# A change to a kernel

A Trainium2 kernel in raw Bass. Each change is traced through the code before it is run; then its result is given, and at the end why.

## The inputs

From the reference program:

~~~python
D_MODEL = 1024
BATCH = 1
SEQ = 256
DEPTH = 2
DEC_BATCH = 1
DEC_SEQ = 1024
PAST_LEN = 256
GRID_W = 64
N_EVEN = (DEPTH + 1) // 2
N_ODD = DEPTH // 2
A_WIDTH = D_MODEL // 2
A_GROUPS = 4
A_GROUP_DIM = A_WIDTH // A_GROUPS
CHUNK = 128
B_HEADS = 4
B_DK = (D_MODEL // 2) // B_HEADS
B_DV = (D_MODEL // 2) // B_HEADS
RET_CHUNK = 128
ROPE_BASE = 10000.0
ROPE_PAIRS_AXIS = B_DK // 4
POOL_WINDOWS = (2, 4, 8, 16)
POOL_GROUPS = len(POOL_WINDOWS)
POOL_DIM = D_MODEL // POOL_GROUPS
D_FF = 4 * D_MODEL
EPS = 1e-6
QK_W = B_HEADS * B_DK
V_W = B_HEADS * B_DV
IN_SPLITS = (A_WIDTH, 2 * A_WIDTH, 2 * A_WIDTH + QK_W, 2 * A_WIDTH + 2 * QK_W,
             2 * A_WIDTH + 2 * QK_W + V_W, 2 * A_WIDTH + 2 * QK_W + 2 * V_W)
IN_WIDTH = 2 * A_WIDTH + 2 * QK_W + 3 * V_W
OUT_WIDTH = A_WIDTH + V_W
kernel_name = "hybrid_gmlp_retention_pool_diffusion_step"
_drawn_inputs = setup_inputs
def setup_inputs(seed: int = 0) -> dict:
    key = jax.random.key(seed)
    ks = jax.random.split(key, 24)
    f32 = jnp.float32
    nrm = lambda k, shape, s: jax.random.normal(k, shape, f32) * s
    gammas = 1.0 - 2.0 ** (-5.0 - jnp.arange(B_HEADS, dtype=f32))
    decay_base = jnp.log(-jnp.log(gammas))
    return {
        "x_prompt": nrm(ks[0], (BATCH, SEQ, D_MODEL), 1.0),
        "x_sample": nrm(ks[1], (DEC_BATCH, DEC_SEQ, D_MODEL), 1.0),
        "state_ret": nrm(ks[2], (DEC_BATCH, N_EVEN, 2, B_HEADS, B_DK, B_DV), 0.5),
        "c": nrm(ks[3], (DEC_BATCH, D_MODEL), 1.0),
        "c_ctx": nrm(ks[4], (D_MODEL,), 1.0),
        "ada_w": nrm(ks[5], (DEPTH, D_MODEL, 6 * D_MODEL), 0.5 * D_MODEL ** -0.5),
        "ada_b": nrm(ks[6], (DEPTH, 6 * D_MODEL), 0.01),
        "norm_mix": 1.0 + nrm(ks[7], (DEPTH, D_MODEL), 0.05),
        "norm_mlp": 1.0 + nrm(ks[8], (DEPTH, D_MODEL), 0.05),
        "mlp_w1": nrm(ks[9], (DEPTH, D_MODEL, D_FF), D_MODEL ** -0.5),
        "mlp_w2": nrm(ks[10], (DEPTH, D_FF, D_MODEL), D_FF ** -0.5),
        "ev_w_in": nrm(ks[11], (N_EVEN, D_MODEL, IN_WIDTH), D_MODEL ** -0.5),
        "ev_w_s": nrm(ks[12], (N_EVEN, A_GROUPS, CHUNK, CHUNK), CHUNK ** -0.5),
        "ev_b_s": 1.0 + nrm(ks[13], (N_EVEN, A_GROUPS, CHUNK), 0.1),
        "ev_vnorm": 1.0 + nrm(ks[14], (N_EVEN, A_GROUPS, A_GROUP_DIM), 0.05),
        "ev_decay": decay_base[None, None, :] + nrm(ks[15], (N_EVEN, 2, B_HEADS), 0.1),
        "ev_w_out": nrm(ks[16], (N_EVEN, OUT_WIDTH, D_MODEL), OUT_WIDTH ** -0.5),
        "od_w_pool": nrm(ks[17], (N_ODD, POOL_GROUPS, POOL_DIM, POOL_DIM), POOL_DIM ** -0.5),
        "od_pool_scale": 1.0 + nrm(ks[18], (N_ODD, D_MODEL), 0.1),
        "final_norm": 1.0 + nrm(ks[19], (D_MODEL,), 0.05),
    }
def setup_inputs(seed=0):
    import zlib
    import numpy as np
    out = dict(_drawn_inputs(seed))
    spreads = {}
    factors = {'ev_b_s': 3.946,
     'ev_vnorm': 7.988,
     'state_ret': 2.749,
     'norm_mlp': 2.959,
     'od_pool_scale': 3.259}
    for name, (base, spread) in spreads.items():
        noise = np.random.default_rng([zlib.crc32(name.encode()), seed]).standard_normal(out[name].shape)
        drawn = base * np.exp(spread * noise) if base else spread * noise
        out[name] = __import__('jax').numpy.asarray(drawn.astype(out[name].dtype))
    for name, factor in factors.items():
        out[name] = (out[name] * factor).astype(out[name].dtype)
    return out
~~~

## The kernel

This version passes the check below. Parts that the changes do not touch are left out, as marked.

~~~python
import numpy as np
import concourse.bass as bass
from concourse import mybir
F32 = mybir.dt.float32
F32R = mybir.dt.float32r
ALU = mybir.AluOpType
ACT = mybir.ActivationFunctionType
P = 128
D = 1024
DT = D // P
SAMPLE, PROMPT = 1024, 256
T = SAMPLE + PROMPT
# ... lines 13 to 20 left out
NMOD = 6 * DT
# ... lines 22 to 25 left out
TB = [(0, 512, 1), (512, 512, 1), (1024, 256, 0)]
NTB = len(TB)
GRP = NTB * DT
# ... lines 29 to 35 left out
U_OUT = N_IN
N_OUT = D // UC
U_MLP = [U_OUT + N_OUT, U_OUT + N_OUT + 2 * NCH + 1]
U_ONE = U_MLP[1]
# ... lines 40 to 45 stand in the diff
ADA_L0 = NMOD - 2 * DT
ADA_OUT_TILES = [range(n, min(n + ADA_BATCH, ADA_L0)) for n in range(ADA_IN, ADA_L0, ADA_BATCH)]
ADA_OPS = 2 * DT
ADA_OUT_AT = {1: (0, 0), 2: (0, 1), 3: (0, 2), 4: (0, 3), 7: (1, 0), 8: (1, 1), 9: (1, 2), 10: (1, 3),
# ... lines 50 to 80 left out
HD = DT // 2
# ... lines 82 to 88 left out
FAST_BANK = [(2, 3, 6, 1, 4, 5, 2, 3)[d] if p == "prompt" else (6, 1)[d % 2] if p in (2, 3, 5) else 2 + d for p, d in FAST_SEQ]
FAST_TILE = [(2, d) if p == "prompt" else (GOES_TO[p][1], HD * GOES_TO[p][0] + d) for p, d in FAST_SEQ]
# ... lines 91 to 95 left out
def products(l, ch):
    if not isinstance(ch, int):
        return FAST_GRP * ch + (GRP - FAST_GRP) if len(FAST[l]) else GRP * ch
    return GRP * ch + (FAST_GRP - GRP) * sum(1 for c in FAST[l] if c < ch)
def halves(l, ch):
    if not isinstance(ch, int):
        return FAST_MID * ch + (PAIRS - FAST_MID) if len(FAST[l]) else PAIRS * ch
    return PAIRS * ch + (FAST_MID - PAIRS) * sum(1 for c in FAST[l] if c < ch)
# ... lines 104 to 111 left out
    return sum(1 for a in ADVANCE if a < s)
# ... lines 113 to 132 left out
SAME_TILE = {"1": ("2", 1), "2": ("1", 0), "pa": ("pa", 1), "pb": ("pb", 1), "6": ("3", 1), "5": ("7", 1), "7": ("5", 0),
# ... lines 134 to 154 left out
def after(eng, sem, n):
    if isinstance(n, int) and n <= 0:
        return
    eng.wait_ge(sem, n)
def build(nc, ctx, x_prompt, x_sample, state_ret, c, c_ctx, ada_w, ada_b, norm_mix, norm_mlp, mlp_w1, mlp_w2,
# ... lines 160 to 168 left out
    X = at("X", A_X, [P, DT, T])
# ... lines 170 to 180 left out
    rows = at("rows", A_R1 + 8, [P, P])
    ada_rows = at("ada_rows", A_R1 + 8.5, [P, P])
    mod_rows = at("mod_rows", A_E, [2, 2 * DT * P])
# ... lines 184 to 230 left out
    csm = small("csm", [P, P + 2 + 64])
    ident = csm[:, 0:P]
    edges = csm[:, P + 2:P + 66].rearrange("p (g s e) -> p g s e", g=4, s=2)
    vec = small("vec", [P, 68])
    adab = small("adab", [P, 2 * NMOD])
    sc2 = small("sc2", [P, DT, 2])
    mod = small("mod", [P, 2, NMOD, 2])
# ... lines 238 to 240 left out
    dec = small("dec", [P, 8])
    ned = small("ned", [P, 8])
    kd = small("kd", [P, 8])
    cd = small("cd", [P, 8])
# ... lines 245 to 280 left out
    bank = [pair[i // 2][:, 512 * (i % 2):512 * (i % 2 + 1)] for i in range(8)]
    ADA_BANK, WS_BANK = bank[7], bank[6]
# ... lines 283 to 293 left out
    wpool_v = od_w_pool[0].rearrange("g (k p) d -> p (g k) d", p=P)
    x_in = [x_sample[0, 0:512].rearrange("(n p) d -> p n d", p=P),
            x_sample[0, 512:1024].rearrange("(n p) d -> p n d", p=P),
            x_prompt[0].rearrange("(n p) d -> p n d", p=P)]
# ... lines 298 to 306 stand in the diff
    w_raw, w_hi, w_lo, a_raw, a_acc, a_mm = sem("w_raw"), sem("w_hi"), sem("w_lo"), sem("a_raw"), sem("a_acc"), sem("a_mm")
    sq_ok, sum_add, sum_mm, rms_ok, rstd_ok = sem("sq_ok"), sem("sum_add"), sem("sum_mm"), sem("rms_ok"), sem("rstd_ok")
    xn_ok, hs_ok, h_hi, h_lo = sem("xn_ok"), sem("hs_ok"), sem("h_hi"), sem("h_lo")
    in_mm, in_ev, ws_in, ws_mm, ws_ev = sem("in_mm"), sem("in_ev"), sem("ws_in"), sem("ws_mm"), sem("ws_ev")
    v_bn, v_stat, v_sd, v_rstd, v_norm = sem("v_bn"), sem("v_stat"), sem("v_sd"), sem("v_rstd"), sem("v_norm")
    sp_mm, t_ok, a_ok, a_hi, a_lo, a_spilled = (sem("sp_mm"), sem("t_ok"), sem("a_ok"), sem("a_hi"), sem("a_lo"),
                                                sem("a_spilled", 2))
    rope_in, swap_in, rot_s, rot_c, rot_ok, gate_out = (sem("rope_in"), sem("swap_in", 2), sem("rot_s"), sem("rot_c"),
                                                        sem("rot_ok"), sem("gate_out"))
    pos_in, tab_exp, tab_ok, state_in, zero_ok = sem("pos_in"), sem("tab_exp"), sem("tab_ok"), sem("state_in"), sem("zero_ok")
    s_out, s_back = sem("s_out", 2), sem("s_back", 2)
    kt_mm, kx_ok, kv_mm, s_ok, new_out = sem("kt_mm"), sem("kx_ok"), sem("kv_mm"), sem("s_ok"), sem("new_out")
    sc_mm, pt_ok, qd_ok, y_mm, y_bn, y_stat = sem("sc_mm"), sem("pt_ok"), sem("qd_ok"), sem("y_mm"), sem("y_bn"), sem("y_stat")
    y_sd, y_rstd, y_nmr, yn_ok, gate_in = sem("y_sd"), sem("y_rstd"), sem("y_nmr"), sem("yn_ok"), sem("gate_in", 2)
    gm_f, gm_b, b_ok, bt_mm, b_hi, b_lo = sem("gm_f"), sem("gm_b"), sem("b_ok"), sem("bt_mm"), sem("b_hi"), sem("b_lo")
    x_back, a_back, out_mm, out_ev = sem("x_back", NTB), sem("a_back"), sem("out_mm"), sem("out_ev")
    band_step, band_ok, band_mm, t_sd, t_rs, t_hi, t_lo = sem("band_step"), sem("band_ok"), sem("band_mm"), sem("t_sd"), sem("t_rs"), sem("t_hi"), sem("t_lo")
    c_mm, p_full, p_hi, p_lo = sem("c_mm"), sem("p_full"), sem("p_hi"), sem("p_lo")
    pool_mm, pool_ev = sem("pool_mm"), sem("pool_ev")
    m1_mm, relu_ok, sqr_ok, mid_hi, mid_lo = (sem("m1_mm", 1), sem("relu_ok", 1), sem("sqr_ok", 1), sem("mid_hi", 1),
                                              sem("mid_lo", 1))
    m2_mm, m2_ev = sem("m2_mm", 2), sem("m2_ev", 2)
    s_add, s_hi, s_lo, t_full = sem("s_add", 1), sem("s_hi", 1), sem("s_lo", 1), sem("t_full", 1)
    yt_mm, yt_sum, yt_sd, yt_rstd, yt_ok, y_done = (sem("yt_mm"), sem("yt_sum"), sem("yt_sd"), sem("yt_rstd"), sem("yt_ok"),
                                                    sem("y_done"))
    fin_in = sem("fin_in")
    x_kept, x_again, g_add, g_full, g_hi, g_lo = (sem("x_kept"), sem("x_again"), sem("g_add"), sem("g_full"), sem("g_hi"),
                                                  sem("g_lo"))
    m_mm, m_act, m_dve = sem("m_mm"), sem("m_act"), sem("m_dve")
    q_add, q_hi, q_lo = sem("q_add"), sem("q_hi"), sem("q_lo")
    f_hi, f_lo, w2_raw = g_hi, g_lo, s_out
    mid_out, mid_in = ada0_in, x_loaded + x_back + a_spilled
# ... lines 339 to 341 left out
        return mid_out[Q[name]], OUT_BASE[Q[name]] + 16 * n
    def in_done(name, n):
        return mid_in[Q[name]], IN_BASE[Q[name]] + 16 * n
    n_mm, n_sq, n_sd, n_rs, n_row, n_xg = sem("n_mm"), sem("n_sq"), sem("n_sd"), sem("n_rs"), sem("n_row"), sem("n_xg")
# ... lines 346 to 351 stand in the diff
        else:
            terms = ((w_hi_ap, m_hi_ap), (w_hi_ap, m_lo_ap), (w_lo_ap, m_hi_ap))
        for n, (a, b) in enumerate(terms):
            mm = nc.tensor.matmul(out, a, b, start=first and n == 0, stop=last and n == 2, skip_group_check=chained)
# ... lines 356 to 374 left out
    def h_part(q, part, d, tb):
        if q == 3:
            return (h1H, h1L)[part][tb][:, d, :]
        return (hH, hL)[part][:, d, cols(tb)]
    MID_PART = {"B11": (0, 0), "B21": (1, 0), "T1": (0, 1), "B22": (1, 1), "T2": (0, 0), "T3": (1, 0), "p0": (0, 2), "p1": (1, 2)}
    def hidden(name):
        if name == "T4":
            return ts4H[:, :], ts4L[:, :], r_b[0][:, :]
        k, tb = MID_PART[name]
        return tuple(m[:, k, cols(tb)] for m in (midH, midL, midF))
# ... lines 385 to 411 left out
    def slot_free(U):
# ... lines 413 to 422 left out
        return (pool_mm, GRP)
    block = ctx.enter_context(nc.Block())
    @block.sync
    def _(sp):
# ... lines 427 to 445 left out
                raw(U, w1_v[l][:, :, bass.ds(ch * UC, UC)])
        def ada_load(batch, pr, l, col, tiles=ADA_BATCH):
            after(sp, a_acc, ADA_OPS * batch)
            sp.dma_start(ada_st[pr][:, :, 0:tiles * P], ada_v[l][:, :, bass.ds(col, tiles * P)]).then_inc(a_raw, 16)
# ... lines 450 to 462 stand in the diff
            if v + 2 <= U_OUT:
                raw_static(v + 2)
            if v in ADA_IN_UNITS:
                b = ADA_IN_UNITS[v]
                ada_load(b, 0, 0, (2 * DT + ADA_BATCH * b) * P)
            if v == 0:
                sp.wait_ge(h_lo, GRP)
# ... lines 470 to 472 left out
            if is_u:
                for tb in range(NTB):
                    for f in range(HT):
# ... lines 476 to 478 left out
                        sp.dma_start(a_dram[0][:, g, cols(tb)], gaH[i % 2][:, 0:w].bitcast(F32)).then_inc(a_spilled[i % 2], 16)
                        sp.wait_ge(a_lo, i + 1)
                        sp.dma_start(a_dram[1][:, g, cols(tb)], gaL[i % 2][:, 0:w].bitcast(F32)).then_inc(a_spilled[i % 2], 16)
# ... lines 482 to 527 left out
        for k in range(2, NT):
# ... lines 529 to 532 left out
            if k in (6, 7):
# ... lines 534 to 536 left out
                sp.dma_start(X[:, ds, cols(0)], x_dram[:, ds, cols(0)]).then_inc(x_back[0], 16)
        for tb in (1, 2):
            sp.wait_ge(sc_mm, min(4 * (tb + 1), NT))
            sp.wait_ge(qd_ok, 2 * min(4 * (tb + 1), NT))
            sp.dma_start(X[:, :, cols(tb)], x_dram[:, :, cols(tb)]).then_inc(x_back[tb], 16)
# ... lines 542 to 600 left out
        sp.wait_ge(pool_ev, GRP)
        for i in range(2):
            sp.dma_start(x_dram[:, HD * i:HD * (i + 1), :], X[:, HD * i:HD * (i + 1), :]).then_inc(x_kept, 16)
# ... lines 604 to 619 left out
        for i, p in enumerate(("5", "6", "7")):
# ... lines 621 to 625 left out
            sp.dma_start(X[:, ds, :], x_dram[:, ds, :]).then_inc(x_again, 16)
# ... lines 627 to 657 left out
    def _(act):
        def split_hi(U, free, slot):
            act.wait_ge(w_raw, 16 * (U + 1))
            act.wait_ge(*free)
            nc.scalar.activation(ringH[slot][:, :], stage[:, :], ACT.Copy).then_inc(w_hi, 1)
        def split_static(U):
            split_hi(U, slot_free(U), U % 2)
# ... lines 665 to 671 stand in the diff
                after(act, sum_add, ADDS[(t, d)] - 1)
                dst = sq_b[ADDS[(t, d)] % 2][:, 0:w]
            nc.scalar.activation(dst, X[:, d, cols(t)], ACT.Square).then_inc(sq_ok, 1)
        def rms(tb):
            act.wait_ge(sum_mm, tb + 1)
            nc.scalar.activation(acc[:, cols(tb)], TOTAL_BANK[tb][:, 0:TB[tb][1]], ACT.Sqrt, bias=eps_t[:, :],
                                 scale=1.0 / D).then_inc(rms_ok, 1)
        def split_hi_half(U, half):
# ... lines 680 to 682 left out
            e = nc.scalar.activation(ringH[U % 2][:, hs], stage[:, hs], ACT.Copy)
            if half == 1:
                e.then_inc(w_hi, 1)
        def apply_hi(tb):
            act.wait_ge(gain_ok, 1)
            for d in range(DT):
                if tb == 1 and d in (3, 5):
                    split_hi_half(1, (d - 3) // 2)
# ... lines 691 to 697 stand in the diff
                (64, ev_vnorm[0])]
        for r, v in vecs:
# ... lines 700 to 717 stand in the diff
        rms(2)
        for b in range(4):
            act.wait_ge(ada0_mm, 2 * (b + 1))
            nc.scalar.activation(mod_rows[0:2, 512 * b:512 * (b + 1)], bank[b][0:2, :], ACT.Copy).then_inc(row_ok, 1)
            if b == 1:
                act.wait_ge(w_raw, 16)
                nc.scalar.activation(ringH[0][:, :], stage[:, :], ACT.Copy).then_inc(w_hi, 1)
        def swap_halves(hd):
            after(act, rot_ok, hd - 1)
            unit = [(k, h) for k, h, _, _ in IN_UNITS].index(("qk"[hd // HEADS], hd % HEADS // HT))
# ... lines 728 to 731 left out
        for ui, (kind, half, _, tok) in enumerate(IN_UNITS):
            for g in range(IN_GROUPS[ui]):
                if ui == 0 and g == 0:
                    apply_hi(0)
# ... lines 736 to 741 stand in the diff
                        for h in range(HEADS):
                            e = nc.scalar.activation(tab[:, a, h, :], tab[:, a, h, :], ACT.Exp,
                                                     scale=ned[:, 4 * (a % 2) + h:4 * (a % 2) + h + 1])
                    e.then_inc(tab_exp, 1)
                act.wait_ge(in_mm, G + 1)
                if tok:
                    src = bank[G if ui == 0 and g < 8 else G % 4][:, 0:UC]
# ... lines 749 to 751 left out
                    elif kind == "val":
# ... lines 753 to 755 left out
                        ev = nc.scalar.activation(val[:, g, lo:hi], src, ACT.Copy)
                    else:
# ... lines 758 to 760 left out
                        ev = nc.scalar.activation(gate_st[:, g, :], src, ACT.Silu)
                else:
# ... lines 763 to 771 left out
                    else:
# ... lines 773 to 775 left out
                        ev = nc.scalar.activation(qk[:, hd, cols(tb)], src, ACT.Copy,
                                                  scale=float(P) ** -0.5 if kind == "k" else 1.0)
# ... lines 778 to 781 left out
                if ui == 2 and g == 3:
# ... lines 783 to 788 left out
                if g == 0 and ui > 0:
                    split_static(ui + 1)
# ... lines 791 to 796 left out
        for k in range(NT + 3):
            m = k - 3
            if 0 <= m < NT:
                act.wait_ge(bt_mm, m + 1)
                nc.scalar.activation(hH[:, HEADS:DT, m * P:(m + 1) * P],
                                     bank[6 + m % 2][:, :].rearrange("p (h i) -> p h i", h=HEADS), ACT.Copy).then_inc(b_hi, 1)
# ... lines 803 to 824 left out
        def tile_sd(q, nth):
            c, j0, j1 = STAT[q], FIRST_TILE[nth], FIRST_TILE[nth + 1]
            act.wait_ge(n_sq, NT * NTH[q] + j1)
            nc.scalar.activation(ysum[:, j0:j1, c + 1], ysum[:, j0:j1, c], ACT.Sqrt, bias=eps_t[:, :], scale=1.0 / D).then_inc(n_sd, 1)
        def norm_hi(q, nth, d):
            tb, i = END_BLOCKS[nth], DT * nth + d
            act.wait_ge(n_xg, GRP * MLP_NTH[q] + i + 1)
            nc.scalar.activation(h_part(q, 0, d, tb), XG[q][i % 2][:, 0:TB[tb][1]], ACT.Identity,
                                 bias=shift(q, d, TB[tb][2])).then_inc(h_hi, 1)
        def pool_sd(j):
            c = STAT[2]
            act.wait_ge(n_sq, NT + j + 1)
            nc.scalar.activation(ysum[:, j, c + 1:c + 2], ysum[:, j, c:c + 1], ACT.Sqrt, bias=eps_t[:, :], scale=1.0 / D).then_inc(t_sd, 1)
        def pool_tile_hi(j):
            c = STAT[2]
            act.wait_ge(t_rs, j + 1)
            nc.scalar.activation(tH[END_TILES[j]][:, :], tile_pair(2, j)[:, :], ACT.Copy, scale=ysum[:, j, c + 2:c + 3]).then_inc(t_hi, 1)
        def pooled_hi(n):
            nth, g = UNITS[n]
            w, cond = TB[END_BLOCKS[nth]][1:]
            for f in range(HT):
# ... lines 846 to 852 left out
                nc.scalar.activation(pH[:, n % 2, f, 0:w], pF[:, f, 0:w], ACT.Copy).then_inc(p_hi, 1)
# ... lines 854 to 903 left out
        def mlp_fast(l, ch):
# ... lines 905 to 913 left out
            def high(name, src=None):
                hi, _, full = hidden(name)
                nc.scalar.activation(hi, full if src is None else src, ACT.Copy).then_inc(mid_hi[l], 1)
            split_hi(U + 1, (m2_mm[l], products(l, ch)), (U_MLP[l] + 1) % 2)
            act.wait_ge(s_add[l], 4 * ch)
            nc.scalar.activation(sumH[:, :, :], sumF[:, :, :], ACT.Copy).then_inc(s_hi[l], 1)
# ... lines 920 to 1129 left out
    def _(pool):
# ... lines 1131 to 1160 left out
        for ui, (kind, half, _, tok) in enumerate(IN_UNITS):
# ... lines 1162 to 1189 left out
        for k in range(NT + 2):
            if k < NT:
                after(pool, y_mm, 2 * (k - 1))
                for d in range(2):
                    nc.gpsimd.tensor_tensor(qd[k % 2][:, d, :, :], qk[:, 0:HEADS, k * P:(k + 1) * P], tab[:, 2 + d, :, :],
                                            ALU.mult).then_inc(qd_ok, 1)
            n = k - 2
            if n >= 0:
# ... lines 1198 to 1200 left out
                nc.gpsimd.tensor_tensor(y1, y1, gt[n % 2][:, 1, :, :].rearrange("p a n -> p (a n)"), ALU.mult).then_inc(gm_b, 1)
# ... lines 1202 to 1208 left out
        def band_tables():
            pool.wait_ge(h_lo, GRP * 2)
# ... lines 1211 to 1220 left out
            for i, c0 in enumerate((PADW, P)):
                nc.gpsimd.tensor_tensor(bandE[i][:, :, :], bandT[:, :, c0:c0 + PADW], edges[:, :, i, :], ALU.mult).then_inc(band_step, 1)
            pool.wait_ge(band_step, 15)
            nc.gpsimd.tensor_tensor(bandM[:, :, PADW:PADW + P], bandT[:, :, PADW:PADW + P],
                                    ident.unsqueeze(1).to_broadcast([P, 4, P]), ALU.subtract).then_inc(band_step, 1)
            for i, c0 in enumerate((0, P - PADW)):
                nc.gpsimd.tensor_tensor(bandE[i][:, :, :], bandE[i][:, :, :],
                                        ident[:, c0:c0 + PADW].unsqueeze(1).to_broadcast([P, 4, PADW]), ALU.subtract).then_inc(band_step, 1)
# ... lines 1229 to 1274 left out
        def quarter_add(full, tb, d, k):
            pool.wait_ge(h_lo, GRP * 2 + DT * (1 + tb) + d + 1)
# ... lines 1277 to 1345 left out
        pool.wait_ge(pool_ev, GRP)
# ... lines 1347 to 1375 left out
    def _(dve):
        V = nc.vector
        def rstd(tb):
            dve.wait_ge(rms_ok, tb + 1)
            V.reciprocal(acc[:, cols(tb)], acc[:, cols(tb)]).then_inc(rstd_ok, 1)
        def gains(q):
            l, m = q // 2, q % 2
            v0 = (32 if m else 16) + DT * l
            V.scalar_tensor_tensor(out=gain[q][:, :, :], in0=mod[:, l, 3 * DT * m + DT:3 * DT * m + 2 * DT, :], scalar=1.0,
                                   in1=vec[:, v0:v0 + DT].unsqueeze(2).to_broadcast([P, DT, 2]),
                                   op0=ALU.add, op1=ALU.mult).then_inc(gain_ok, 1)
        def mods(l, j0, j1, col, nth, copies=2):
            V.tensor_tensor(mod[:, l, j0:j1, :],
                            ADA_BANK[:, col:col + 2 * copies * (j1 - j0)].rearrange("p (j c r) -> p j c r", c=2, r=copies)[:, :, :, 0],
                            adab[:, NMOD * l + j0:NMOD * l + j1].unsqueeze(2).to_broadcast([P, j1 - j0, 2]),
                            ALU.add).then_inc(mod_ok, 1)
            dve.wait_ge(mod_ok, nth)
        def apply(tb):
            w, cond = TB[tb][1:]
            def modulated(d):
                i = DT * tb + d
                dve.wait_ge(*xn_done(tb, d))
                after(dve, h_lo, i - 1)
                V.tensor_scalar(hs_b[i % 2][:, 0:w], xnT[:, d, cols(tb)], gain[0][:, d, cond:cond + 1], shift(0, d, cond),
                                ALU.mult, ALU.add).then_inc(hs_ok, 1)
            def lower(d):
                i = DT * tb + d
                dve.wait_ge(h_hi, i + 1)
                dve.wait_ge(hs_ok, i + 1)
                V.tensor_tensor(hL[:, d, cols(tb)], hs_b[i % 2][:, 0:w], hH[:, d, cols(tb)].bitcast(F32),
                                ALU.subtract).then_inc(h_lo, 1)
            for d in range(DT):
                modulated(d)
                if d > 0:
                    lower(d - 1)
            lower(DT - 1)
        def ada_part(batch, pr, part, parts, tiles=ADA_BATCH):
# ... lines 1413 to 1416 left out
            for i in range(per * part, per * (part + 1)):
# ... lines 1418 to 1420 left out
                if k == 0:
                    V.tensor_scalar(acc, src, sc2[:, k, cond:cond + 1], None, ALU.mult).then_inc(a_acc, 1)
                else:
                    dve.wait_ge(a_acc, ADA_OPS * batch + i - 1)
                    V.scalar_tensor_tensor(out=acc, in0=src, scalar=sc2[:, k, cond:cond + 1], in1=acc,
                                           op0=ALU.mult, op1=ALU.add).then_inc(a_acc, 1)
        def update(mm, n, ev, src, gate_ap, t, d, own=None):
            dve.wait_ge(mm, n)
            if own is not None:
                after(dve, *own)
# ... lines 1431 to 1457 stand in the diff
        ada_batch(0)
        for n in range(NT):
            dve.wait_ge(in_ev, IN_CUM[1] + n + 1)
            for g in range(4):
# ... lines 1462 to 1470 left out
        for n in range(NT):
            for g in range(4):
                a, j = vtok[:, n, g * P:(g + 1) * P], 4 * n + g
                e = V.tensor_scalar(a, a, vmv[:, j, 0:1], vmv[:, j, 1:2], ALU.subtract, ALU.mult)
# ... lines 1475 to 1478 left out
        for half in range(HT):
            ui = 3 + half
            b = ADA_IN_UNITS[ui]
            for g6 in range(NTB * HT):
# ... lines 1483 to 1487 left out
                V.scalar_tensor_tensor(out=ga[i % 2][:, 0:w].rearrange("p (c i) -> p c i", **chunks),
                                       in0=bank[4 + i % 2][:, 0:w].rearrange("p (c i) -> p c i", **chunks),
                                       scalar=vec[:, 64 + g:65 + g],
                                       in1=bias_b[:, g, :].unsqueeze(1).to_broadcast([P, w // P, P]),
                                       op0=ALU.mult, op1=ALU.add).then_inc(t_ok, 1)
                dve.wait_ge(t_ok, i + 1)
                dve.wait_ge(in_ev, IN_CUM[ui] + g6 + 1)
                V.tensor_tensor(ga[i % 2][:, 0:w], ga[i % 2][:, 0:w], ug[i % 2][:, 0:w], ALU.mult).then_inc(a_ok, 1)
# ... lines 1496 to 1498 left out
        for hd in range(2 * HEADS):
            dve.wait_ge(swap_in[hd % 2], 32 * (hd // 2 + 1))
            V.tensor_tensor(swap[hd % 2][:, :], swap[hd % 2][:, :], rope[:, 1, :], ALU.mult).then_inc(rot_s, 1)
            dve.wait_ge(rot_s, hd + 1)
            dve.wait_ge(rot_c, hd + 1)
            V.tensor_tensor(qk[:, hd, 0:SAMPLE], qk[:, hd, 0:SAMPLE], swap[hd % 2][:, :], ALU.add).then_inc(rot_ok, 1)
            if hd % 2 == 1:
                ada_batch(3 + hd // 2)
        ada_batch(BATCHES_IN - 1)
# ... lines 1508 to 1514 stand in the diff
                dve.wait_ge(kt_mm, 2 * j + d + 1)
                after(dve, kv_mm, 2 * (j - 2) + d + 1)
                V.tensor_tensor(kx[j % 2][:, d, :, :], bank[4 + d][:, :].rearrange("p (h e) -> p h e", h=HEADS),
                                kd[:, 4 * d:4 * d + 4].unsqueeze(2).to_broadcast([P, HEADS, P]), ALU.mult).then_inc(kx_ok, 1)
            for d in range(2):
# ... lines 1520 to 1525 left out
                for h in range(HEADS):
                    e = V.scalar_tensor_tensor(out=dst[:, h, :], in0=src[:, h, :], scalar=cd[:, 4 * d + h:4 * d + h + 1],
                                               in1=bank[6 + d][:, h * P:(h + 1) * P], op0=ALU.mult, op1=ALU.add)
# ... lines 1529 to 1531 left out
        for k in range(NT + 3):
            if k < NT:
                dve.wait_ge(sc_mm, k + 1)
                after(dve, y_mm, 2 * (k - 1))
                for d in range(2):
                    V.tensor_tensor(pt[k % 2][:, d, :, :], bank[k % 2][:, :].rearrange("p (h i) -> p h i", h=HEADS),
                                    tab[:, d, :, :], ALU.mult).then_inc(pt_ok, 1)
            m = k - 2
            if 0 <= m < NT:
# ... lines 1541 to 1543 left out
                V.tensor_tensor(y0, y0, gt[m % 2][:, 0, :, :].rearrange("p a n -> p (a n)"), ALU.mult).then_inc(gm_f, 1)
# ... lines 1545 to 1561 left out
            if 0 <= n < NT:
# ... lines 1563 to 1565 left out
                V.scalar_tensor_tensor(out=rnm[n % 2][:, :], in0=rmv[n % 2][:, :, 0], scalar=-1.0, in1=rmv[n % 2][:, :, 1],
                                       op0=ALU.mult, op1=ALU.mult).then_inc(y_nmr, 1)
# ... lines 1568 to 1572 left out
        def norm_scaled(q, nth, d):
# ... lines 1574 to 1576 left out
            after(dve, h_lo, GRP * TURN[q] + i - 1 if i > 1 else 0)
            V.scalar_tensor_tensor(out=XG[q][i % 2][:, 0:w], in0=X[:, d, cols(tb)], scalar=gain[q][:, d, cond:cond + 1],
                                   in1=ROW_BANK[:, 0:w], op0=ALU.mult, op1=ALU.mult).then_inc(n_xg, 1)
        def norm_lower(q, nth, d):
            tb, i = END_BLOCKS[nth], DT * nth + d
            dve.wait_ge(h_hi, GRP * TURN[q] + i + 1)
# ... lines 1583 to 1595 left out
        def pool_tile_lo(j):
            c, n = STAT[2], END_TILES[j]
            dve.wait_ge(t_hi, j + 1)
            V.scalar_tensor_tensor(out=tL[n][:, :], in0=tile_pair(2, j)[:, :], scalar=ysum[:, j, c + 2:c + 3],
                                   in1=tH[n][:, :].bitcast(F32), op0=ALU.mult, op1=ALU.subtract).then_inc(t_lo, 1)
# ... lines 1601 to 1638 left out
        def finish(j):
# ... lines 1640 to 1645 left out
            V.scalar_tensor_tensor(out=ytok[n][:, :], in0=pair[END_PAIR[j]][:, :], scalar=ysum[:, j, 2:3], in1=fin[:, :],
                                   op0=ALU.mult, op1=ALU.mult).then_inc(yt_ok, 1)
        def pool_mods():
# ... lines 1649 to 1651 left out
            V.tensor_tensor(gpool[:, :, :], mod[:, 1, 2 * DT:3 * DT, :], vec[:, 56:56 + DT].unsqueeze(2).to_broadcast([P, DT, 2]),
                            ALU.mult).then_inc(gain_ok, 1)
# ... lines 1654 to 1660 left out
        def mlp(l, ch, first=False, last=False):
            n0 = NTB * HT * ch
            def hidden_lo(g):
                dve.wait_ge(mid_hi[l], halves(l, ch) + g + 1)
                tb = blocks[g // HT]
                V.tensor_tensor(midL[:, g % HT, cols(tb)], r_b[g % 3][:, 0:TB[tb][1]],
                                midH[:, g % HT, cols(tb)].bitcast(F32), ALU.subtract).then_inc(mid_lo[l], 1)
            blocks = END_BLOCKS if first or last else range(NTB)
            for g in range(NTB * HT):
                dve.wait_ge(relu_ok[l], n0 + g + 1)
                r = r_b[g % 3][:, 0:TB[blocks[g // HT]][1]]
                V.tensor_tensor(r, r, r, ALU.mult).then_inc(sqr_ok[l], 1)
# ... lines 1673 to 1693 left out
        def mlp_fast(l, ch):
            n0, h0, p0 = PAIRS * ch, halves(l, ch), products(l, ch)
            def square(g):
                dve.wait_ge(relu_ok[l], n0 + g + 1)
                V.tensor_tensor(r_b[g][:, :], r_b[g][:, :], r_b[g][:, :], ALU.mult).then_inc(sqr_ok[l], 1)
            def lower(name, src=None):
                hi, lo, full = hidden(name)
                dve.wait_ge(mid_hi[l], h0 + LO_ORDER.index(name) + 1)
                V.tensor_tensor(lo, full if src is None else src, hi.bitcast(F32), ALU.subtract).then_inc(mid_lo[l], 1)
            def evict(n):
                t, d = FAST_TILE[n]
                own = earlier(FAST_TILE, n)
# ... lines 1706 to 1747 left out
        dve.wait_ge(m2_ev[0], GRP)
# ... lines 1749 to 1815 left out
        def first_pass(s, c):
            ch = 2 * s + c
            m0, a0, d0 = first_mm(ch), first_act(ch), first_dve(ch)
            def total(name, buf, src, p, copy):
                dve.wait_ge(m_mm, m0 + M_AT[p])
                dve.wait_ge(m_act, a0 + A_AT[copy])
                V.tensor_tensor(buf[:, :], buf[:, :], src[:, :], ALU.add).then_inc(m_dve, 1)
            def relu_squared(name, buf):
# ... lines 1824 to 1826 left out
                V.scalar_tensor_tensor(out=out1[name][:, :], in0=buf[:, :], scalar=0.0, in1=buf[:, :], op0=ALU.max,
                                       op1=ALU.mult).then_inc(m_dve, 1)
# ... lines 1829 to 1841 left out
        def mid_low(s, name, n=None):
            dve.wait_ge(f_hi, F_PASS + 8 * s + (PIECES.index(name) if n is None else n) + 1)
            V.tensor_tensor(fL[name][:, :, :], fF[name][:, :, :], fH[name][:, :, :].bitcast(F32), ALU.subtract).then_inc(f_lo, 1)
        def second_pass(s, plain=False):
            for p in SEQ2:
                t, d0 = SECOND_TO[p]
                own, back = SAME_TILE[p]
                for d in range(HD):
                    if isinstance(s, int) and s == 0 and own != p and back == 1 or isinstance(s, int) and s == 0 and own == p:
                        dve.wait_ge(x_again, 16 * 3)
                        before = None
                    else:
                        before = (m2_ev[1], at2(s - back, own, d))
# ... lines 1855 to 1893 left out
    def _(pe):
        def ada_total(batch, tiles, pr, col):
            pe.wait_ge(a_acc, ADA_OPS * (batch + 1))
            for j in range(tiles):
                for i in range(2):
                    mm = nc.tensor.matmul(ADA_BANK[:, col(4 * j + 2 * i)], ada_acc[pr][:, j, i, :], ones[:, 0:2], start=True,
                                          stop=True)
            mm.then_inc(a_mm, 1)
# ... lines 1902 to 1934 stand in the diff
        def state_keys(st):
            j = ADVANCE.index(st)
            for d in range(2):
                n = RSTEPS[st][d]
# ... lines 1939 to 1941 left out
                for h in range(HEADS):
                    mm = nc.tensor.transpose(bank[4 + d][:, h * P:(h + 1) * P], qk[:, HEADS + h, n * P:(n + 1) * P], ident)
                mm.then_inc(kt_mm, 1)
        def state_values(st):
            j = ADVANCE.index(st)
# ... lines 1947 to 1958 left out
        for ui, (kind, half, _, tok) in enumerate(IN_UNITS):
            pe.wait_ge(w_lo, ui + 1)
            wH, wL = (r[ui % 2][:, :].rearrange("p (k n) -> p k n", k=DT) for r in (ringH, ringL))
            if ui == 0:
# ... lines 1963 to 1974 left out
            for g in range(IN_GROUPS[ui] if ui > 0 else 0):
                tb = (0 if g < 4 else 1 if g < 8 else 2) if tok else g // HT
                after(pe, in_ev, G - 3)
                for k in range(DT):
# ... lines 1979 to 1982 left out
                    else:
                        fs = slice((g % HT) * P, (g % HT + 1) * P)
                        mm = pair_pass(bank[G % 4][:, 0:TB[tb][1]], wH[:, k, fs], wL[:, k, fs], hH[:, k, cols(tb)],
                                       hL[:, k, cols(tb)], k == 0, k == DT - 1)
# ... lines 1987 to 2117 left out
        def mlp(l, ch, first=False, last=False):
# ... lines 2119 to 2124 left out
            for nth, tb in enumerate(blocks):
                for f in range(HT):
# ... lines 2127 to 2132 left out
                    for k in range(DT):
                        if first and f == 0:
                            pe.wait_ge(h_lo, GRP * (l + 1) + DT * nth + k + 1)
# ... lines 2136 to 2169 left out
        def mlp_fast(l, ch):
# ... lines 2171 to 2178 left out
            def second_product(n):
                p, d = FAST_SEQ[n]
                w_name, m_name = FACTORS[p]
                own = earlier(FAST_BANK, n)
                pe.wait_ge(m2_ev[l], p0 + own + 1)
                pe.wait_ge(mid_lo[l], h0 + LO_ORDER.index(m_name) + 1)
# ... lines 2185 to 2187 left out
            def prompt_product(n):
                d = FAST_SEQ[n][1]
                own = earlier(FAST_BANK, n)
# ... lines 2191 to 2410 left out
def constants():
# ... lines 2412 to 2420 left out
    rows, cs = np.meshgrid(j, j, indexing="ij")
# ... lines 2422 to 2447 left out
~~~

## The check

Each version is built for the chip and then run in the instruction-level simulator with its race detector on. The run must end, and the outputs must be finite and agree with the reference within bounds. A version can fail by a data race, a semaphore race, a deadlock, NaN or inf, wrong values, a read of memory that it has not written, or a refusal by the build. The simulator fills memory that was never written with NaN and refuses most reads of bytes that still belong to an earlier tile.

## Change 1, to the kernel above

~~~diff
--- before.py
+++ after.py
@@ -40,6 +40,7 @@
 U_POOL = U_MLP[1] - 1
 IN_GROUPS = [NT if tok else NTB * HT for _, _, _, tok in IN_UNITS]
 IN_CUM = [sum(IN_GROUPS[:i]) for i in range(N_IN + 1)]
+XT_ACT = range(1, 2 * DT, 3)
 ADA_BATCH = NMOD // NCH
 ADA_IN_UNITS = {0: 0, 3: 1, 4: 2, 5: 3, 6: 4, 7: 5, 8: 6, 9: 7}
 ADA_IN = ADA_BATCH * len(ADA_IN_UNITS)
@@ -298,9 +299,10 @@
     y_out = [y_sample[0, n * P:(n + 1) * P, :] for n in range(NS)] + [y_prompt[0, n * P:(n + 1) * P, :] for n in range(2)]
     def sem(name, n=None):
         return nc.alloc_semaphore(name) if n is None else [nc.alloc_semaphore(f"{name}{i}") for i in range(n)]
-    const_in, x_loaded, ada0_in = sem("const_in"), sem("x_loaded", NTB), sem("ada0_in", 8)
+    xt_act = sem("xt_act")
+    csm_in, const_in, x_loaded, ada0_in = sem("csm_in"), sem("const_in"), sem("x_loaded", NTB), sem("ada0_in", 8)
     fill_ok, vec_mm, vec_ev, silu_ok = sem("fill_ok"), sem("vec_mm"), sem("vec_ev"), sem("silu_ok")
-    dec_exp, dec_neg, dec_tab = sem("dec_exp"), sem("dec_neg"), sem("dec_tab")
+    dec_tab = sem("dec_tab")
     xt_mm, xt_ev, x_spilled, ada0_mm, mod_ok, gain_ok = (sem("xt_mm"), sem("xt_ev"), sem("x_spilled"), sem("ada0_mm"),
                                                          sem("mod_ok"), sem("gain_ok"))
     xn_v, row_ok, row_mm = sem("xn_v"), sem("row_ok"), sem("row_mm")
@@ -346,6 +348,9 @@
     def cols(tb):
         t0, w, _ = TB[tb]
         return slice(t0, t0 + w)
+    def x_block_in(i):
+        own = sum(a <= i for a in XT_ACT)
+        return (xt_act, own) if i in XT_ACT else (xt_ev, i + 1 - own)
     def pair_pass(out, w_hi_ap, w_lo_ap, m_hi_ap, m_lo_ap, first, last, weights_moving=False, chained=False):
         if weights_moving:
             terms = ((m_hi_ap, w_hi_ap), (m_hi_ap, w_lo_ap), (m_lo_ap, w_hi_ap))
@@ -450,13 +455,12 @@
         for tb in range(NTB):
             n0, n1 = TB[tb][0] // P, (TB[tb][0] + TB[tb][1]) // P
             sp.dma_start(xtok[:, n0:n1, :], x_in[tb]).then_inc(x_loaded[tb], 16)
-            if tb == 0:
-                sp.wait_ge(const_in, 16 * 10)
         for i in range(8):
             sp.dma_start(ada0[i][:, :, :], ada_v[0][:, :, i * UC:(i + 1) * UC]).then_inc(ada0_in[i], 16)
         raw_static(0)
         raw_static(1)
-        sp.wait_ge(xt_ev, GRP)
+        sp.wait_ge(xt_ev, GRP - len(XT_ACT))
+        sp.wait_ge(xt_act, len(XT_ACT))
         sp.dma_start(x_dram, X[:, :, :]).then_inc(x_spilled, 16)
         for v in range(N_IN):
             is_u = IN_UNITS[v][0] == "u"
@@ -665,7 +669,10 @@
         def square(i):
             t, d = BY_BLOCK[i]
             w = TB[t][1]
-            act.wait_ge(xt_ev, i + 1)
+            if i in XT_ACT:
+                act.wait_ge(xt_mm, i + 1)
+                nc.scalar.activation(X[:, d, cols(t)], bank[i % 4][:, 0:w], ACT.Copy).then_inc(xt_act, 1)
+            act.wait_ge(*x_block_in(i))
             if d == 0:
                 dst = acc[:, cols(t)]
             else:
@@ -691,7 +698,7 @@
                 i = DT * tb + d
                 act.wait_ge(hs_ok, i + 1)
                 nc.scalar.activation(hH[:, d, cols(tb)], hs_b[i % 2][:, 0:TB[tb][1]], ACT.Copy).then_inc(h_hi, 1)
-        act.dma_start(csm[:, :], small_const).then_inc(const_in, 16)
+        act.dma_start(csm[:, :], small_const).then_inc(csm_in, 16)
         vecs = [(0, c_ctx.rearrange("(k p) -> k p", p=P)), (8, c[0].rearrange("(k p) -> k p", p=P)),
                 (16, norm_mix.rearrange("l (k p) -> (l k) p", p=P)), (32, norm_mlp.rearrange("l (k p) -> (l k) p", p=P)),
                 (48, final_norm.rearrange("(k p) -> k p", p=P)), (56, od_pool_scale[0].rearrange("(k p) -> k p", p=P)),
@@ -700,18 +707,25 @@
             act.dma_start(rows[r:r + v.shape[0], :], v).then_inc(const_in, 16)
         act.dma_start(ada_rows[0:2 * NMOD, :], ada_b.rearrange("l (k p) -> (l k) p", p=P)).then_inc(const_in, 16)
         act.dma_start(dec[:, :], ev_decay.rearrange("o a h -> o (a h)").to_broadcast([P, 8])).then_inc(const_in, 16)
-        act.wait_ge(const_in, 16 * 10)
-        nc.scalar.activation(dec[:, :], dec[:, :], ACT.Exp).then_inc(dec_exp, 1)
-        act.wait_ge(dec_neg, 1)
-        nc.scalar.activation(kd[:, 0:4], ned[:, 0:4], ACT.Exp, scale=csm[:, P:P + 1]).then_inc(dec_tab, 1)
-        nc.scalar.activation(kd[:, 4:8], ned[:, 4:8], ACT.Exp, scale=csm[:, P + 1:P + 2]).then_inc(dec_tab, 1)
-        nc.scalar.activation(cd[:, :], ned[:, :], ACT.Exp, scale=float(P)).then_inc(dec_tab, 1)
-        act.wait_ge(vec_ev, 1)
-        nc.scalar.activation(sc2[:, :, :].rearrange("p k c -> p c k"), vec[:, 0:16].rearrange("p (c k) -> p c k", c=2),
-                             ACT.Silu).then_inc(silu_ok, 1)
+        def decay_tables():
+            act.wait_ge(csm_in, 16)
+            act.wait_ge(const_in, 16 * 9)
+            nc.scalar.activation(dec[:, :], dec[:, :], ACT.Exp).then_inc(dec_tab, 1)
+            act.wait_ge(dec_tab, 1)
+            nc.scalar.activation(ned[:, :], dec[:, :], ACT.Copy, scale=-1.0).then_inc(dec_tab, 1)
+            act.wait_ge(dec_tab, 2)
+            nc.scalar.activation(kd[:, 0:4], ned[:, 0:4], ACT.Exp, scale=csm[:, P:P + 1]).then_inc(dec_tab, 1)
+            nc.scalar.activation(kd[:, 4:8], ned[:, 4:8], ACT.Exp, scale=csm[:, P + 1:P + 2]).then_inc(dec_tab, 1)
+            nc.scalar.activation(cd[:, :], ned[:, :], ACT.Exp, scale=float(P)).then_inc(dec_tab, 1)
+        def silu():
+            act.wait_ge(vec_ev, 1)
+            nc.scalar.activation(sc2[:, :, :].rearrange("p k c -> p c k"), vec[:, 0:16].rearrange("p (c k) -> p c k", c=2),
+                                 ACT.Silu).then_inc(silu_ok, 1)
         act.wait_ge(fill_ok, 2)
         for i in range(GRP):
             square(i)
+            if i == HD:
+                silu()
             if i == 2 * DT - 1:
                 rms(0)
         rms(1)
@@ -736,6 +750,8 @@
                     apply_hi(1)
                 if ui == 0 and g == 2:
                     apply_hi(2)
+                if ui == 5 and g == 0:
+                    decay_tables()
                 if ui == 10 and g == 1:
                     act.wait_ge(pos_in, 16)
                     for a in range(4):
@@ -1431,27 +1447,32 @@
             V.scalar_tensor_tensor(out=X[:, d, cols(t)], in0=src[:, 0:TB[t][1]], scalar=gate_ap, in1=X[:, d, cols(t)],
                                    op0=ALU.mult, op1=ALU.add).then_inc(ev, 1)
         dve.wait_ge(fill_ok, 2)
-        dve.wait_ge(dec_exp, 1)
-        V.tensor_scalar(ned[:, :], dec[:, :], -1.0, None, ALU.mult).then_inc(dec_neg, 1)
-        dve.wait_ge(vec_mm, 1)
-        V.tensor_copy(vec[:, :], bank[5][:, 0:68]).then_inc(vec_ev, 1)
-        dve.wait_ge(vec_mm, 2)
-        V.tensor_copy(adab[:, :], bank[4][:, 0:2 * NMOD]).then_inc(vec_ev, 1)
         for i, (t, d) in enumerate(BY_BLOCK):
             dve.wait_ge(xt_mm, i + 1)
-            V.tensor_copy(X[:, d, cols(t)], bank[i % 4][:, 0:TB[t][1]]).then_inc(xt_ev, 1)
-        for tb in range(NTB):
-            rstd(tb)
+            if i not in XT_ACT:
+                V.tensor_copy(X[:, d, cols(t)], bank[i % 4][:, 0:TB[t][1]]).then_inc(xt_ev, 1)
+            if i == DT - 1:
+                dve.wait_ge(vec_mm, 1)
+                V.tensor_copy(vec[:, :], bank[5][:, 0:68]).then_inc(vec_ev, 1)
+                dve.wait_ge(vec_mm, 2)
+                V.tensor_copy(adab[:, :], bank[4][:, 0:2 * NMOD]).then_inc(vec_ev, 1)
+        def normal_half(tb):
             dve.wait_ge(rstd_ok, tb + 1)
             for d in range(1, DT, 2):
                 V.tensor_tensor(xnT[:, d, cols(tb)], X[:, d, cols(tb)], acc[:, cols(tb)], ALU.mult).then_inc(xn_v, 1)
-        dve.wait_ge(row_mm, 1)
+        for tb in range(2):
+            rstd(tb)
+            normal_half(tb)
+        rstd(2)
+        dve.wait_ge(row_mm, 4)
         dve.wait_ge(vec_ev, 2)
         mods(0, 0, 2 * DT, 0, 1, 1)
         gains(0)
         dve.wait_ge(gain_ok, 1)
-        for tb in range(NTB):
-            apply(tb)
+        apply(0)
+        normal_half(2)
+        apply(1)
+        apply(2)
         def ada_batch(b):
             ada_part(b, 0, 0, 1)
         dve.wait_ge(silu_ok, 1)
@@ -1508,7 +1529,7 @@
         dve.wait_ge(a_mm, BATCHES_IN)
         mods(0, 2 * DT, 5 * DT, ADA_COL0, 2)
         gains(1)
-        dve.wait_ge(dec_tab, 3)
+        dve.wait_ge(dec_tab, 5)
         dve.wait_ge(state_in, 32)
         for j, st in enumerate(ADVANCE):
             for d in range(2):
@@ -1902,33 +1923,43 @@
         def total(tb):
             pe.wait_ge(sum_add, ADDS[(tb, DT - 1)] + 1)
             nc.tensor.matmul(TOTAL_BANK[tb][:, 0:TB[tb][1]], ones[:, :], acc[:, cols(tb)], start=True, stop=True).then_inc(sum_mm, 1)
-        pe.wait_ge(const_in, 16 * 10)
-        nc.tensor.transpose(bank[5][:, 0:68], rows[0:68, :], ident[0:68, 0:68]).then_inc(vec_mm, 1)
-        nc.tensor.transpose(bank[4][:, 0:2 * NMOD], ada_rows[0:2 * NMOD, :], ident[0:2 * NMOD, 0:2 * NMOD]).then_inc(vec_mm, 1)
+        pe.wait_ge(csm_in, 16)
         pe.wait_ge(fill_ok, 2)
         for tb in range(NTB):
             pe.wait_ge(x_loaded[tb], 16)
             n0 = TB[tb][0] // P
             for d in range(DT):
                 i = DT * tb + d
-                after(pe, xt_ev, i - 3)
+                if i > 3:
+                    pe.wait_ge(*x_block_in(i - 4))
                 for n in range(TB[tb][1] // P):
                     mm = nc.tensor.transpose(bank[i % 4][:, n * P:(n + 1) * P], xtok[:, n0 + n, d * P:(d + 1) * P], ident)
                 mm.then_inc(xt_mm, 1)
+            if tb == 0:
+                pe.wait_ge(const_in, 16 * 9)
+                nc.tensor.transpose(bank[5][:, 0:68], rows[0:68, :], ident[0:68, 0:68]).then_inc(vec_mm, 1)
+                nc.tensor.transpose(bank[4][:, 0:2 * NMOD], ada_rows[0:2 * NMOD, :],
+                                    ident[0:2 * NMOD, 0:2 * NMOD]).then_inc(vec_mm, 1)
+        def mod_columns(b):
+            pe.wait_ge(row_ok, b + 1)
+            for j in range(4 * b, 4 * b + 4):
+                mm = nc.tensor.transpose(ADA_BANK[:, 2 * j:2 * j + 2], mod_rows[0:2, j * P:(j + 1) * P], ident[0:2, 0:2])
+            mm.then_inc(row_mm, 1)
         pe.wait_ge(silu_ok, 1)
-        pe.wait_ge(xt_ev, GRP)
+        pe.wait_ge(xt_ev, GRP - len(XT_ACT))
+        pe.wait_ge(xt_act, len(XT_ACT))
         for i in range(8):
             pe.wait_ge(ada0_in[i], 16)
             for k in range(DT):
                 mm = nc.tensor.matmul(bank[i // 2][0:2, UC * (i % 2):UC * (i % 2 + 1)], sc2[:, k, :], ada0[i][:, k, :],
                                       start=(k == 0), stop=(k == DT - 1))
             mm.then_inc(ada0_mm, 1)
-            if i in (0, 3, 5):
-                total((0, 3, 5).index(i))
-        for j in range(2 * DT):
-            after(pe, row_ok, j // 4 + 1)
-            mm = nc.tensor.transpose(ADA_BANK[:, 2 * j:2 * j + 2], mod_rows[0:2, j * P:(j + 1) * P], ident[0:2, 0:2])
-        mm.then_inc(row_mm, 1)
+            if i in (0, 2, 4):
+                total((0, 2, 4).index(i))
+            if i in (5, 6):
+                mod_columns(i - 5)
+        mod_columns(2)
+        mod_columns(3)
         def ada_in_total(b):
             c0 = ADA_COL0 + 4 * ADA_BATCH * b
             ada_total(b, ADA_BATCH, 0, lambda i: slice(c0 + i, c0 + i + 2))
~~~

### Trace

1. Hunks in order.
- `XT_ACT = range(1, 2 * DT, 3)` is added.
- Semaphores `xt_act` and `csm_in` are added; `dec_exp` and `dec_neg` go.
- `x_block_in(i)` is added.
- SP loses its `const_in` wait; its spill of X waits on two semaphores.
- ACT's `square` copies some blocks from banks 0-3 to `X`.
- The `csm` load moves to `csm_in`.
- The decay work becomes `decay_tables()`, called at `ui == 5`; `silu()` runs after square 4.
- DVE drops `ned` and the copies in `XT_ACT`, moves the `vec`/`adab` copies (banks 5, 4), interleaves `normal_half`, and waits `row_mm` 4.
- The `dec_tab` wait goes from 3 to 5.
- PE moves the vector transposes after block 0, moves the totals, and splits the `ADA_BANK` transposes into `mod_columns`.

2. Counts. `XT_ACT` is 1, 4, 7, 10, 13, five entries. GRP is 3 * 8 = 24, so `GRP - len(XT_ACT)` is 19. `x_block_in(0)` gives (xt_ev, 1); 1 gives (xt_act, 1); 2 gives (xt_ev, 2); 3 gives (xt_ev, 3); 12 has own = 4, so (xt_ev, 9), and the DVE blocks through 12 are 0, 2, 3, 5, 6, 8, 9, 11, 12, nine of them. Block 23 gives (xt_ev, 19). Each semaphore has one incrementing engine, so no threshold can be met by the wrong producer.

3. Banks 0-3. PE writes `bank[i % 4]` after `pe.wait_ge(*x_block_in(i - 4))`, the previous occupant. At i = 5 it waits for xt_act 1, ACT's copy out of bank 1; at i = 17 it waits for (xt_act, 5), block 13 in bank 1. ACT reads after `act.wait_ge(xt_mm, i + 1)`. The Trainium skill's PSUM page says two engines on one bank and quadrant collide; here ACT and DVE hold different blocks, and PE returns to a bank only after its reader has incremented. ACT may read PSUM and write SBUF, and `X` is used as fp32, so the operand is legal.

4. Does ACT read its own write too early? After the copy, `act.wait_ge(*x_block_in(i))` is (xt_act, own), so the square waits for the copy to complete.

5. Could the early part deadlock? `silu()` follows square 4 and needs `vec_ev` 1, which DVE gives after its trip i = 7. That trip needs xt_mm 8. PE's blocks 4 to 7 need blocks 0 (DVE), 1 (ACT, in square 1), 2 and 3 (DVE). DVE skips copies 4 and 7, so it needs nothing further from ACT. PE then does the vector transposes after `const_in` 144, whose DMAs ACT queued earlier. There is no cycle.

6. `rms(0)` after square 15 is the next candidate. It waits for `sum_mm` 1, from `total(0)` after ada0 trip 0, and PE first waits for xt_ev 19 and xt_act 5. ACT's last copy is at 13, before `rms(0)`. PE's blocks 16-23 need blocks 12-19 freed: 13 by ACT, the others by DVE, which never waits for ACT in that loop. The chain runs forward. Had an ACT block been past 15 it would have stalled; the range ends at 13.

7. Totals and rows. `total(1)` after i = 2 needs the squares up to 15, already issued. `total(2)` after i = 4 needs squares 16-23, which follow `rms(0)`. `mod_columns(0)` at i = 5 waits for row_ok 1; ACT reaches row 0 after `rms(2)`, needing sum_mm 3, given at i = 4, and ada0_mm 2, given at i = 1. `mod_columns(1)` at i = 6 needs ada0_mm 4, given at i = 3. Rows 2 and 3 need 6 and 8; column groups 2 and 3 come after the loop. ACT's ring split after row 1 waits for `w_raw`, whose load SP queues before its X waits; any wait inside `raw_static` is left out. The row_mm increments are 2 + 2 = 4, and DVE waits for 4.

8. Could the moved column transposes hit a bank still in use? They write bank 7, while ACT reads banks 0-3 for rows. `TOTAL_BANK` is left out; every `rms` read precedes the row increments on ACT and the transposes wait for those, so even sharing bank 7 would be ordered. DVE's reads of banks 4 and 5 precede its later xt_ev copies, and PE waits for xt_ev 19 before totals.

9. Constants. The vecs list has seven entries, plus `ada_rows` and `dec`: nine, times 16 = 144, matching `16 * 9`. `csm` is alone on `csm_in`. PE's `ident` is covered by the csm_in wait, and `decay_tables` waits for both. SP's removed wait guarded no visible buffer: it did not order the ada0 and stage loads behind the reads of `rows`.

10. The `rows` lifetime is longer: squares into `sq_b` can now precede the read of `rows`. Would they overlap? `rows` is at `A_R1 + 8`, 512 bytes, and `ada_rows` half a unit on. The offsets of `sq_b` are in omitted lines, so an overlap is not shown.

11. Decay. The dec_tab increments are 1 (exp), 2 (`ned`) and 3-5 (`kd` twice, `cd`). ACT waits for 1 before reading `dec` and 2 before reading `ned`. `Copy` with `scale=-1.0` gives the negative that DVE used to make. DVE waits for 5 before using `kd` and `cd`. ACT's later Exp with `scale=ned` at unit 10 comes after the dec_tab 2 wait. Nothing printed reads these before unit 5.

12. DVE's new order. `normal_half(tb)` waits for rstd_ok tb + 1, and the xn_v order stays blocks 0, 1, 2. For X blocks that ACT wrote, such as d = 1 and 7, the rstd_ok chain passes through `rms` on ACT, after the xt_act wait. `normal_half(2)` now follows `apply(0)` and needs only DVE's own rstd(2). `apply(0)` needs xn_v 4, already issued, and ACT's `apply_hi(0)`, which comes after the rows. `gains(0)` reads `vec` after vec_ev 2. DVE writes `xnT` for block 0 right after `rstd(0)`; the even halves written elsewhere and the aliases of `xnT` are left out. PE has finished `xtok` by then, since total(0) follows every transpose.

13. `ada0` lies unread in trips 1-7 while that early `xnT` write happens. Whether the two share bytes is in omitted lines; no printed address says so.

14. Weighing. The riskiest new access is ACT's read of banks 0-3 beside PE's reuse, closed by `pe.wait_ge(*x_block_in(i - 4))`; the likeliest stall, `rms(0)`, closes because 13 is below 15. What remains is unseen aliasing of `rows`, `sq_b` and `xnT`, or an unprinted wait on an old count. The forecast is that the version passes.

Verdict before the run: it passes the check (chance of passing: 80 in 100).

### Result

The version passed the check. It also gave the right result on a Trainium2 chip.

## Why change 1 passed

A near version deadlocked:

~~~text
DeadlockException: Deadlock detected!
simulate(): machine quiescent with 26 timeline(s) still parked — deadlock:
  core 0 I-1100: parked on SemWait { wait: SyncWait { sync_type: semaphore, id: 136, ant_name: Some("sum_mm"), wait_mode: sem_ge_imm, wait_value: Some(1), wait_reg: None }, receive_overhead_ns: 8 }
  core 0 I-277: parked on SemWait { wait: SyncWait { sync_type: semaphore, id: 130, ant_name: Some("w_lo"), wait_mode: sem_ge_imm, wait_value: Some(1), wait_reg: None }, receive_overhead_ns: 0 }
[cut]
~~~

From that version to this one:

~~~diff
--- before.py
+++ after.py
@@ -41,4 +41,5 @@
 IN_GROUPS = [NT if tok else NTB * HT for _, _, _, tok in IN_UNITS]
 IN_CUM = [sum(IN_GROUPS[:i]) for i in range(N_IN + 1)]
+XT_ACT = range(1, 2 * DT, 3)
 ADA_BATCH = NMOD // NCH
 ADA_IN_UNITS = {0: 0, 3: 1, 4: 2, 5: 3, 6: 4, 7: 5, 8: 6, 9: 7}
@@ -349,5 +350,6 @@
         return slice(t0, t0 + w)
     def x_block_in(i):
-        return (xt_act, i // 3 + 1) if i % 3 == 1 else (xt_ev, i + 1 - (i + 1) // 3)
+        own = sum(a <= i for a in XT_ACT)
+        return (xt_act, own) if i in XT_ACT else (xt_ev, i + 1 - own)
     def pair_pass(out, w_hi_ap, w_lo_ap, m_hi_ap, m_lo_ap, first, last, weights_moving=False, chained=False):
         if weights_moving:
@@ -458,6 +460,6 @@
         raw_static(0)
         raw_static(1)
-        sp.wait_ge(xt_ev, GRP - GRP // 3)
-        sp.wait_ge(xt_act, GRP // 3)
+        sp.wait_ge(xt_ev, GRP - len(XT_ACT))
+        sp.wait_ge(xt_act, len(XT_ACT))
         sp.dma_start(x_dram, X[:, :, :]).then_inc(x_spilled, 16)
         for v in range(N_IN):
@@ -668,5 +670,5 @@
             t, d = BY_BLOCK[i]
             w = TB[t][1]
-            if i % 3 == 1:
+            if i in XT_ACT:
                 act.wait_ge(xt_mm, i + 1)
                 nc.scalar.activation(X[:, d, cols(t)], bank[i % 4][:, 0:w], ACT.Copy).then_inc(xt_act, 1)
@@ -1448,5 +1450,5 @@
         for i, (t, d) in enumerate(BY_BLOCK):
             dve.wait_ge(xt_mm, i + 1)
-            if i % 3 != 1:
+            if i not in XT_ACT:
                 V.tensor_copy(X[:, d, cols(t)], bank[i % 4][:, 0:TB[t][1]]).then_inc(xt_ev, 1)
             if i == DT - 1:
@@ -1945,6 +1947,6 @@
             mm.then_inc(row_mm, 1)
         pe.wait_ge(silu_ok, 1)
-        pe.wait_ge(xt_ev, GRP - GRP // 3)
-        pe.wait_ge(xt_act, GRP // 3)
+        pe.wait_ge(xt_ev, GRP - len(XT_ACT))
+        pe.wait_ge(xt_act, len(XT_ACT))
         for i in range(8):
             pe.wait_ge(ada0_in[i], 16)
~~~

It holds because ACT's last block copy comes before ACT's first wait on a PE total. `XT_ACT = range(1, 2 * DT, 3)` gives 1, 4, 7, 10, 13, while `rms(0)` is issued after square 15 and waits for `sum_mm` 1. PE issues `total(0)` only after `pe.wait_ge(xt_ev, GRP - len(XT_ACT))` and `pe.wait_ge(xt_act, len(XT_ACT))`, that is 19 and 5. ACT has issued all five copies by then, and DVE's 19 copies wait for nothing that `rms(0)` produces.

In the near version `if i % 3 == 1:` also gave ACT blocks 16, 19 and 22, which come after `rms(0)` in ACT's program. PE needed block 16 freed before writing block 20, through `x_block_in(16)`, which was (`xt_act`, 6), and later waited for `xt_act` 8. Only five increments could arrive, so `total(0)` was never reached. The message's wait on `sum_mm` for 1 matches `act.wait_ge(sum_mm, tb + 1)` at tb = 0; that it is ACT's I-1100 is likely, since the message names no engine. The `w_lo` wait is likely downstream: the first ring split on ACT comes right after row 1, behind `rms(0)`. The deciding rule comes from the code: an engine's program must not place an increment behind a wait that depends on it.

The trace in hindsight. The forecast was right. Step 6 decided it: it places ACT's last copy, 13, before `rms(0)`, notes PE's wait for `xt_ev` 19 and `xt_act` 5, and says a copy past 15 would have stalled. The near version's run shows that stall. 

Steps 7, 8, 10, 12 and 13 rested partly on left-out lines: `raw_static`, `TOTAL_BANK`, the place of `sq_b`, the even halves and aliases of `xnT`, and `ada0`. The pass settles these for the simulator's checks, and the chip run separately gave the right result. The trace named no second fault.

To carry over. When work in a shared loop is divided between two engines, list each engine's program order and check that every increment another engine must collect before it can give a result is issued before the wait on that result, here the last `xt_act` copy against `rms(0)`.
